# A change to a kernel

A Trainium2 kernel in raw Bass. Each change is traced through the code before it is run; then its result is given, and at the end why.

## The inputs

From the reference program:

~~~python
D_MODEL = 2048
BATCH = 1
SEQ = 256
DEPTH = 2
N_A = DEPTH // 2
N_B = DEPTH - N_A
CHUNK = 128
D_A = D_MODEL
G_A = 16
GD_A = D_A // G_A
N_HEADS = 16
HEAD_DIM = 128
D_B = N_HEADS * HEAD_DIM
BLOCK_Q = 128
D_FF = 5632
CONV_W = 3
EPS = 1e-6
kernel_name = "yoco_gmlp_stickbreaking_hybrid"
_drawn_inputs = setup_inputs
def setup_inputs(seed: int = 0) -> dict:
    key = jax.random.key(seed)
    ks = jax.random.split(key, 24)
    f32 = jnp.float32
    def nrm(k, shape, scale):
        return jax.random.normal(k, shape, f32) * scale
    def gain(k, shape):
        return 1.0 + 0.02 * jax.random.normal(k, shape, f32)
    return {
        "x": jax.random.normal(ks[0], (BATCH, SEQ, D_MODEL), f32),
        "pre_mix_g": gain(ks[1], (DEPTH, D_MODEL)),
        "post_mix_g": gain(ks[2], (DEPTH, D_MODEL)),
        "pre_ffn_g": gain(ks[3], (DEPTH, D_MODEL)),
        "post_ffn_g": gain(ks[4], (DEPTH, D_MODEL)),
        "a_w_in": nrm(ks[5], (N_A, D_MODEL, 2 * D_A), D_MODEL ** -0.5),
        "a_v_norm_g": gain(ks[6], (N_A, D_A)),
        "a_w_spatial": nrm(ks[7], (N_A, G_A, CHUNK, CHUNK), CHUNK ** -0.5),
        "a_b_spatial": gain(ks[8], (N_A, G_A, CHUNK)),
        "a_w_out": nrm(ks[9], (N_A, D_A, D_MODEL), D_A ** -0.5),
        "kv_norm_g": gain(ks[10], (D_MODEL,)),
        "w_k": nrm(ks[11], (D_MODEL, D_B), D_MODEL ** -0.5),
        "w_v": nrm(ks[12], (D_MODEL, D_B), D_MODEL ** -0.5),
        "b_w_q": nrm(ks[13], (N_B, D_MODEL, D_B), D_MODEL ** -0.5),
        "b_w_o": nrm(ks[14], (N_B, D_B, D_MODEL), D_B ** -0.5),
        "ffn_w_up": nrm(ks[15], (DEPTH, D_MODEL, 2 * D_FF), D_MODEL ** -0.5),
        "ffn_conv_w": nrm(ks[16], (DEPTH, CONV_W, 2 * D_FF), CONV_W ** -0.5),
        "ffn_conv_b": nrm(ks[17], (DEPTH, 2 * D_FF), 0.02),
        "ffn_w_down": nrm(ks[18], (DEPTH, D_FF, D_MODEL), D_FF ** -0.5),
    }
def setup_inputs(seed=0):
    import zlib
    import numpy as np
    out = dict(_drawn_inputs(seed))
    spreads = {}
    factors = {'post_ffn_g': 3.572, 'a_v_norm_g': 16.501, 'a_b_spatial': 11.111, 'kv_norm_g': 86.701}
    for name, (base, spread) in spreads.items():
        noise = np.random.default_rng([zlib.crc32(name.encode()), seed]).standard_normal(out[name].shape)
        drawn = base * np.exp(spread * noise) if base else spread * noise
        out[name] = __import__('jax').numpy.asarray(drawn.astype(out[name].dtype))
    for name, factor in factors.items():
        out[name] = (out[name] * factor).astype(out[name].dtype)
    return out
~~~

## The kernel

This version passes the check below. Parts that the changes do not touch are left out, as marked.

~~~python
from contextlib import ExitStack
import concourse.bass as bass
from concourse import mybir
ALU = mybir.AluOpType
ACT = mybir.ActivationFunctionType
AX = mybir.AxisListType
F32 = mybir.dt.float32
F32R = mybir.dt.float32r
P = 128
BLK = 512
UK = 2
RING = 4
EPS = 1e-6
# ... lines 14 to 17 left out
        self.w, self.starts, self.step, self.pairs = w, starts, step, pairs
        self.units = w.shape[0] // (UK * P)
        self.first = before.end if before else 0
        self.block0 = before.block_end if before else 0
        self.end = self.first + 2 * pairs * self.units
        self.block_end = self.block0 + 2 * pairs
    def column(self, i, h):
        return self.starts[h] + i * self.step
    def unit(self, b):
        return self.first + b * self.units
def build_trunk(nc, x, pre_mix_g, post_mix_g, pre_ffn_g, post_ffn_g, a_w_in, a_v_norm_g, a_w_spatial,
                a_b_spatial, a_w_out, kv_norm_g, w_k, w_v, b_w_q, b_w_o, ffn_w_up, ffn_conv_w,
                ffn_conv_b, ffn_w_down, out):
    _, T, D = x.shape
    NH = T // P
    KT = D // P
    G = a_w_spatial.shape[1]
    FF = ffn_w_down.shape[1]
    FT = FF // P
    HEADS = w_k.shape[1] // P
    NB = D // BLK
    TB = BLK // P
    FP = FF // BLK
    TAPS = ffn_conv_w.shape[1]
    PAD = TAPS - 1
    ATT = T + P
    STEPS = HEADS // 2
    LAST = NB - 1
    SCALE = float(P) ** -0.5
    assert T == 2 * P and G == KT and HEADS == KT and a_w_spatial.shape[2] == P
    gate_v = Phase(None, a_w_in[0], (D, D + BLK), 2 * BLK, NB // 2)
    gate_u = Phase(gate_v, a_w_in[0], (0, BLK), 2 * BLK, NB // 2)
# ... lines 50 to 52 left out
    q_in = Phase(down0, b_w_q[0], (0, BLK), 2 * BLK, NB // 2)
    k_in = Phase(q_in, w_k, (0, BLK), 2 * BLK, NB // 2)
# ... lines 55 to 59 left out
    UP, DOWN = (up0, up1), (down0, down1)
    NORMED = (a_out, down0, b_out, down1)
    POST_GAIN = (post_mix_g[0], post_ffn_g[0], post_mix_g[1], post_ffn_g[1])
# ... lines 63 to 67 left out
    def place(name, shape, dtype, start):
        return nc.alloc_sbuf_tensor_at(name, [shape[0], *shape[1:]], dtype, offset=start)
    def sb(name, shape, dtype=F32):
        size = 4
        for n in shape[1:]:
            size *= n
        return place(name, shape, dtype, region(size))
    KB = 1024
    h = sb("h", [P, NH, D])
    raw = sb("raw", [P, RING, UK, BLK])
    w_hi = sb("w_hi", [P, RING, UK, BLK], F32R)
    w_lo = sb("w_lo", [P, RING, UK, BLK], F32R)
    x_at = region(32 * KB)
    x_parts = place("x_parts", [P, KT, 2, T], F32R, x_at)
    mixed = place("mixed", [P, NH, D], F32, x_at)
    post_gain = place("post_gain", [P, D], F32, x_at + 16 * KB)
    att = place("att", [P, HEADS, ATT], F32, x_at)
# ... lines 85 to 91 stand in the diff
    ws_t = place("ws_t", [P, G, P], F32, arena + 64 * KB)
    v_gain = place("v_gain", [P, D], F32, arena + 72 * KB)
    bias_row = place("bias_row", [1, G, P], F32, arena + 72 * KB)
    v_square = place("v_square", [P, G, P], F32, arena + 80 * KB)
    ws_nat = place("ws_nat", [P, G, P], F32, arena + 32 * KB)
# ... lines 97 to 99 left out
    val = place("val", [P, NH, D], F32, arena)
    q_t = place("q_t", [P, HEADS, T], F32, arena + 16 * KB)
    k_t = place("k_t", [P, HEADS, T], F32, arena + 32 * KB)
    kv_parts = place("kv_parts", [P, KT, 2, T], F32R, arena + 48 * KB)
    o_parts = place("o_parts", [P, KT, 2, T], F32R, arena + 48 * KB)
    low = sb("low", [P, TB, T])
# ... lines 106 to 119 stand in the diff
    conv_cols = sb("conv_cols", [P, 2, TAPS + 1, 2 * FT])
    half_neg = sb("half_neg", [P, KT * NH])
    block_sq = sb("block_sq", [P, NH, NB])
# ... lines 123 to 134 stand in the diff
    with ExitStack() as ctx:
        ps = ctx.enter_context(nc.psum_tensor("ps", [P, 8, BLK], F32))
        def sem(name):
            return ctx.enter_context(nc.semaphore(name))
        x_loaded = [sem(f"x_loaded{i}") for i in range(NH)]
# ... lines 140 to 143 left out
        post_gain_loaded = sem("post_gain_loaded")
# ... lines 145 to 147 left out
        spatial_turned = sem("spatial_turned")
        columns_ready = sem("columns_ready")
        ws_ready = sem("ws_ready")
# ... lines 151 to 153 left out
        unit_used = sem("unit_used")
        evacuated = sem("evacuated")
# ... lines 156 to 158 left out
        v_normed = sem("v_normed")
        group_mixed = sem("group_mixed")
# ... lines 161 to 166 stand in the diff
        h_new = sem("h_new")
# ... lines 168 to 174 stand in the diff
        conv_step = sem("conv_step")
        silu_ready = sem("silu_ready")
# ... lines 177 to 187 left out
        stored = sem("stored")
        def token_bank(h_):
            return 2 * h_
        def column_bank(h_, flip=0):
            return 4 * ((h_ + flip) % 2)
        def turned(k):
            if k < 8:
                return ps[:, k, 0:T]
            return ps[:, 4 + (k - 8) // 2, (k % 2) * T:(k % 2 + 1) * T]
        def att_slot(n):
            part = {1: "scores", 2: "softplus", 0: "weights"}.get(n % 4)
# ... lines 199 to 202 left out
        def _(sp):
            def load_pair(ph, i, fresh=False):
                for hb in range(2):
                    for u in range(ph.units):
                        k = hb * ph.units + u
                        if not (fresh and k < RING):
                            sp.wait_ge(unit_split, i * (2 * ph.units) + (ph.first + k - RING + 1))
# ... lines 210 to 212 left out
            for half in range(NH):
                sp.dma_start(h[:, half, :], x[0, half * P:(half + 1) * P, :]).then_inc(x_loaded[half], 16)
            for ph in phases:
                if ph is gate_v:
# ... lines 217 to 226 stand in the diff
            pool.memset(ident[:, :], 0.0).then_inc(constants, 1)
            pool.memset(ones[:, :], 1.0).then_inc(constants, 1)
# ... lines 229 to 232 left out
            pool.affine_select(out=later[:, :], in_=ones[:, :], compare_op=ALU.is_gt, fill=0.0,
                               base=0, pattern=[[-1, P]], channel_multiplier=1).then_inc(constants, 1)
# ... lines 235 to 255 stand in the diff
                pool.wait_ge(v_step, 7 + half)
                if half == 0:
                    pool.wait_ge(v_gain_loaded, 16)
                vh = v_nat[:, half, :, :].rearrange("p g d -> p (g d)")
                pool.tensor_tensor(vh, vh, v_gain[:, :], ALU.mult).then_inc(v_normed, 1)
            pool.wait_ge(v_normed, NH)
            pool.dma_start(bias_row[:, :, :], a_b_spatial).then_inc(bias_loaded, 16)
            for s, ph in enumerate(NORMED):
                if s == 2:
                    pool.wait_ge(weighted, STEPS)
# ... lines 266 to 272 stand in the diff
        def _(act):
            def units(base, a, b):
                for k in range(a, b):
                    slot = k % RING
                    if isinstance(base, int):
                        act.wait_ge(raw_loaded[slot], 16 * ((base + k) // RING + 1))
                    else:
                        act.wait_ge(raw_loaded[slot], base_loads[0] + 16 * (k // RING + 1))
                    if not isinstance(base, int) or base + k >= RING:
                        act.wait_ge(unit_used, base + (k - RING + 1))
                    act.copy(w_hi[:, slot, :, :], raw[:, slot, :, :]).then_inc(unit_hi, 1)
            base_loads = [None]
            def copy_low(ph, block_no, low_no, used, bank, scale=None):
                act.wait_ge(unit_used, used)
                act.wait_ge(evacuated, block_no)
                src = ps[:, bank:bank + TB, T:2 * T]
                ins = act.copy(low[:, :, :], src) if scale is None else act.mul(low[:, :, :], src, scale)
# ... lines 290 to 311 stand in the diff
                    for name in PRE_GAIN[t]:
                        to = kv_parts if name == "kv" else x_parts
                        c = GAIN_AT[name] + k
                        ins = act.activation(to[:, k, HI, :], turned(k), ACT.Copy, scale=gains[:, c:c + 1])
                    ins.then_inc(x_hi_ready, 1)
# ... lines 317 to 319 left out
            act.dma_start(gain_rows[4 * KT:5 * KT, :], kv_norm_g.rearrange("(k p) -> k p", p=P)).then_inc(rows_loaded, 16)
            act.dma_start(gain_rows[5 * KT:6 * KT, :], a_v_norm_g[0].rearrange("(k p) -> k p", p=P)
                          ).then_inc(rows_loaded, 16)
            for layer in range(2):
                r = layer * (TAPS + 1)
                act.dma_start(conv_rows[0:2 * FT, r:r + TAPS, :], ffn_conv_w[layer].rearrange("t (f p) -> f t p", p=P)
                              ).then_inc(rows_loaded, 16)
# ... lines 327 to 351 stand in the diff
                if b == 0:
                    gelu_v(LAST)
# ... lines 354 to 374 left out
            for b in range(1, NB):
                units(a_out.unit(b), 0, RING)
                square(0, b - 1)
                units(a_out.unit(b), RING, U)
# ... lines 379 to 389 stand in the diff
                    act.wait_ge(gated, j)
                act.activation(silu[:, :, :], conv[:, :, :], ACT.Silu).then_inc(silu_ready, 1)
            def ffn_high(layer, i):
                act.wait_ge(gated, i + layer * FP + 1)
                act.copy(g_parts[:, bass.ds(i * TB, TB), HI, :], conv[:, :, :]).then_inc(g_hi_ready, 1)
# ... lines 395 to 435 left out
            for ph in (q_in, k_in):
                for b in range(NB):
# ... lines 438 to 440 left out
                    done, bank = ph.block0 + b - 1, column_bank((b + 1) % 2)
                    scaled = (ph is q_in) or b == 0
                    copy_low(ph, done, None, ph.unit(b), bank, SCALE if scaled else None)
                    units(ph.unit(b), RING, U)
# ... lines 445 to 451 stand in the diff
                    act.wait_ge(att_dve, 5 * (j - 1) + 3)
                act.activation(att_log[:, :, :], ps[:, 4:6, 0:ATT], ACT.Abs).then_inc(att_act, 1)
                act.wait_ge(att_act, 4 * j + 1)
                act.activation(att_log[:, :, :], att_log[:, :, :], ACT.Exp, scale=-1.0).then_inc(att_act, 1)
# ... lines 456 to 461 left out
            for n in range(v_in.units * NB + RING):
# ... lines 463 to 468 left out
                part, j = att_slot(n)
# ... lines 470 to 493 left out
        def _(dve):
            def units(base, a, b):
                for k in range(a, b):
                    slot = k % RING
                    dve.wait_ge(unit_hi, base + (k + 1))
                    dve.tensor_tensor(w_lo[:, slot, :, :], raw[:, slot, :, :], w_hi[:, slot, :, :].bitcast(F32),
                                      ALU.subtract).then_inc(unit_split, 1)
            ordered = [0]
            def link(ins):
                ordered[0] += 1
                ins.then_inc(dve_order, 1)
                dve.wait_ge(dve_order, ordered[0])
            def add_low(to, low_no, bank, scale=None):
                dve.wait_ge(low_copied, low_no)
                src = ps[:, bank:bank + TB, 0:T]
                if scale is None:
                    dve.tensor_tensor(to, src, low[:, :, :], ALU.add).then_inc(evacuated, 1)
# ... lines 511 to 544 stand in the diff
                    for name in PRE_GAIN[t]:
                        to = kv_parts if name == "kv" else x_parts
                        c = GAIN_AT[name] + k
                        ins = dve.scalar_tensor_tensor(out=to[:, k, LO, :], in0=turned(k), scalar=gains[:, c:c + 1],
                                                       in1=to[:, k, HI, :].bitcast(F32),
                                                       op0=ALU.mult, op1=ALU.subtract)
                    ins.then_inc(x_ready, 1)
            link(dve.memset(conv_in[:, :, 0:PAD], 0.0))
            dve.wait_ge(rows_turned, 1)
# ... lines 554 to 566 stand in the diff
                    dve.wait_ge(evacuated, gate_v.block_end)
                dve.tensor_tensor(v_square[:, :, :], v_nat[:, half, :, :], v_nat[:, half, :, :], ALU.mult
                                  ).then_inc(v_step, 1)
            def sum_v(half):
                dve.wait_ge(v_step, 2 * half + 1)
                dve.tensor_reduce(v_sum[:, half, :], v_square[:, :, :], AX.X, ALU.add).then_inc(v_step, 1)
# ... lines 573 to 576 left out
            def norm_v(half):
                dve.wait_ge(v_step, 6)
                dve.tensor_tensor(v_nat[:, half, :, :], v_nat[:, half, :, :],
# ... lines 580 to 586 stand in the diff
            sum_v(0)
            units(gate_u.unit(0), RING + 1, RING + 2)
# ... lines 589 to 630 left out
            for b in range(1, NB):
                units(a_out.unit(b), 0, RING)
                gain_block(0, b - 1)
# ... lines 634 to 646 stand in the diff
                    w = conv_cols[:, layer, tap, bass.ds(tile, 1)]
                    src = conv_in[:, m, tap:tap + T]
# ... lines 649 to 651 left out
                    else:
                        ins = dve.scalar_tensor_tensor(out=conv[:, m, :], in0=src, scalar=w, in1=conv[:, m, :],
                                                       op0=ALU.mult, op1=ALU.add)
                ins.then_inc(conv_step, 1)
            def ffn_block(layer, i, part, base, a, e):
# ... lines 657 to 664 stand in the diff
                units(base, a + RING + 1, a + RING + 2)
# ... lines 666 to 670 left out
                if part:
                    dve.wait_ge(conv_step, ff * 3 + 3)
                    dve.tensor_tensor(conv[:, :, :], conv[:, :, :], silu[:, :, :], ALU.mult).then_inc(gated, 1)
                units(base, a + RING + 3, e)
                if part:
                    dve.wait_ge(g_hi_ready, i + (layer * FP + 1))
                    dve.tensor_tensor(g_parts[:, bass.ds(i * TB, TB), LO, :], conv[:, :, :],
                                      g_parts[:, bass.ds(i * TB, TB), HI, :].bitcast(F32), ALU.subtract
                                      ).then_inc(g_ready, 1)
# ... lines 680 to 686 stand in the diff
                    units(base, 0, RING)
                    ffn_block(layer, i - 1, 1, base, 0, U)
# ... lines 689 to 703 left out
            low_no = NB + 2 * FP
            for ph in (q_in, k_in):
# ... lines 706 to 716 stand in the diff
                if j:
                    dve.wait_ge(summed, j)
                dve.scalar_tensor_tensor(out=att_sp[:, :, :], in0=ps[:, 4:6, 0:ATT], scalar=0.0, in1=att_log[:, :, :],
                                         op0=ALU.max, op1=ALU.add).then_inc(att_dve, 1)
                dve.wait_ge(att_dve, 5 * j + 1)
                dve.tensor_tensor(att_sp[:, :, :], att_sp[:, :, :],
                                  mask[:, :].unsqueeze(1).to_broadcast([P, 2, ATT]), ALU.mult).then_inc(att_dve, 1)
                dve.scalar_tensor_tensor(out=log_beta[:, :, :], in0=ps[:, 4:6, 0:ATT], scalar=0.0,
                                         in1=att_log[:, :, :], op0=ALU.min, op1=ALU.subtract).then_inc(att_dve, 1)
            def att_exponent(j):
# ... lines 727 to 731 left out
                dve.tensor_tensor(att[:, 2 * j:2 * j + 2, :], att_exp[:, :, :],
                                  mask[:, :].unsqueeze(1).to_broadcast([P, 2, ATT]), ALU.mult).then_inc(att_dve, 1)
            for n in range(v_in.units * NB + RING):
# ... lines 735 to 740 stand in the diff
                elif part == "weights":
# ... lines 742 to 752 left out
            for b in range(1, NB):
                units(b_out.unit(b), 0, RING)
                gain_block(2, b - 1)
# ... lines 756 to 766 stand in the diff
                        k = hb * ph.units + u
                        slot = k % RING
                        pe.wait_ge(unit_split, i * (2 * ph.units) + (ph.first + k + 1))
# ... lines 770 to 775 stand in the diff
                                first, last = kt == 0, kt == KT - 1
                                pe.matmul(ps[:, bank + m, :], w_hi[:, slot, kk, m * P:(m + 1) * P],
                                          src[:, kt, :, :].rearrange("p a t -> p (a t)"), start=first, stop=False,
                                          skip_group_check=True)
# ... lines 780 to 785 stand in the diff
                for half in range(NH):
                    t0 = half * P
                    for kk in range(UK):
                        kt = UK * u + kk
                        first, last = kt == 0, kt == UK * ph.units - 1
                        to = ps[:, bank + half, :]
# ... lines 792 to 820 stand in the diff
                c = (r % (TAPS + 1)) * 2 * FT
# ... lines 822 to 837 stand in the diff
            pe.wait_ge(bias_loaded, 16)
            pe.wait_ge(evacuated, gate_u.block_end)
            for g2 in range(G // 2):
# ... lines 841 to 843 left out
                for j in range(4):
                    g, chunk = 2 * g2 + j // 2, j % 2
                    mm = pe.matmul(ps[:, g2, j * P:(j + 1) * P], v_nat[:, chunk, g, :], ws_t[:, g, :],
                                   start=False, stop=(j == 3), skip_group_check=True)
                mm.then_inc(group_mixed, 1)
            pe.wait_ge(group_gated, 4)
            with pe.Fori(0, a_out.pairs) as i:
# ... lines 851 to 870 stand in the diff
                        hd = 2 * j + a
                        pe.matmul(ps[:, 4 + a, 0:T], k_t[:, hd, 0:P], q_t[:, hd, :], start=True, stop=True)
                        mm = pe.matmul(ps[:, 4 + a, T:ATT], k_t[:, hd, P:T], q_t[:, hd, P:T], start=True, stop=True)
                    mm.then_inc(scored, 1)
                def sum_later(j):
                    pe.wait_ge(att_dve, 5 * j + 2)
                    if j:
                        pe.wait_ge(att_dve, 5 * (j - 1) + 4)
                    for a in range(2):
                        pe.matmul(ps[:, 6 + a, 0:ATT], later[:, :], att_sp[:, a, :], start=True, stop=False,
                                  skip_group_check=True)
                        mm = pe.matmul(ps[:, 6 + a, P:T], ones[:, :], att_sp[:, a, T:ATT], start=False, stop=True,
                                       skip_group_check=True)
                    mm.then_inc(summed, 1)
                for n in range(v_in.units * NB):
                    hb, u = n // v_in.units % 2, n % v_in.units
                    pe.wait_ge(unit_split, v_in.first + n + 1)
# ... lines 888 to 897 stand in the diff
                    for a in range(2):
# ... lines 899 to 901 left out
                        mm = pe.matmul(ps[:, j, a * T + P:(a + 1) * T], val[:, 1, hd * P:(hd + 1) * P],
                                       att[:, hd, T:ATT], start=False, stop=True, skip_group_check=True)
                    mm.then_inc(weighted, 1)
# ... lines 905 to 924 left out
~~~

## The check

Each version is built for the chip and then run in the instruction-level simulator with its race detector on. The run must end, and the outputs must be finite and agree with the reference within bounds. A version can fail by a data race, a semaphore race, a deadlock, NaN or inf, wrong values, a read of memory that it has not written, or a refusal by the build. The simulator fills memory that was never written with NaN and refuses most reads of bytes that still belong to an earlier tile.

## Change 1, to the kernel above

~~~diff
--- before.py
+++ after.py
@@ -85,7 +85,6 @@
     log_beta = place("log_beta", [P, 2, ATT], F32, x_at + 24 * KB)
     att_exp = place("att_exp", [P, 2, ATT], F32, x_at + 27 * KB)
     arena = region(FT * 2 * T * 4)
-    hn = place("hn", [P, NH, D], F32, arena)
     u_t = place("u_t", [P, KT, T], F32, arena)
     v_nat = place("v_nat", [P, NH, G, P], F32, arena + 16 * KB)
     mix_parts = place("mix_parts", [P, KT, 2, T], F32R, arena + 32 * KB)
@@ -106,14 +105,19 @@
     conv_in = sb("conv_in", [P, TB, PAD + T])
     conv_at = region(TB * T * 4)
     conv = place("conv", [P, TB, T], F32, conv_at)
+    v_sum = place("v_sum", [P, NH, G], F32, conv_at + KB)
+    v_mean = place("v_mean", [P, NH, G], F32, conv_at + KB + 128)
+    v_scale = place("v_scale", [P, NH, G], F32, conv_at + KB + 256)
     att_sp = place("att_sp", [P, 2, ATT], F32, conv_at)
     silu_at = region(TB * T * 4)
     silu = place("silu", [P, TB, T], F32, silu_at)
     att_log = place("att_log", [P, 2, ATT], F32, silu_at)
+    diag = place("diag", [P, NH, P], F32, conv_at)
     junk = place("junk", [P, NH, BLK], F32, silu_at)
     ident = sb("ident", [P, P])
     later = sb("later", [P, P])
     ones = sb("ones", [P, P])
+    row_scale = sb("row_scale", [P, T])
     mask = sb("mask", [P, ATT])
     NGAIN = 6 * KT
     gains = sb("gains", [P, NGAIN])
@@ -123,12 +127,10 @@
     post_sum = sb("post_sum", [P, NH])
     post_mean = sb("post_mean", [P, NH])
     post_scale = sb("post_scale", [P, NH])
+    stream_sq = sb("stream_sq", [P, NH, NB])
     pre_sum = sb("pre_sum", [P, NH])
     pre_mean = sb("pre_mean", [P, NH])
     pre_scale = sb("pre_scale", [P, NH])
-    v_sum = sb("v_sum", [P, NH, G])
-    v_mean = sb("v_mean", [P, NH, G])
-    v_scale = sb("v_scale", [P, NH, G])
     assert at["next"] <= nc.sbuf_usable_end, at["next"] - nc.sbuf_usable_end
     GAIN_AT = {"mix0": 0, "mix1": KT, "ffn0": 2 * KT, "ffn1": 3 * KT, "kv": 4 * KT}
     PRE_GAIN = (("mix0",), ("ffn0",), ("mix1", "kv"), ("ffn1",))
@@ -161,6 +163,7 @@
         group_gated = sem("group_gated")
         group_hi = sem("group_hi")
         group_ready = sem("group_ready")
+        half_done = sem("half_done")
         squared = sem("squared")
         post_meaned = sem("post_meaned")
         post_scaled = sem("post_scaled")
@@ -168,7 +171,10 @@
         pre_squared = sem("pre_squared")
         pre_meaned = sem("pre_meaned")
         pre_scaled = sem("pre_scaled")
-        hn_ready = sem("hn_ready")
+        diag_ready = sem("diag_ready")
+        row_spread = sem("row_spread")
+        row_ready = sem("row_ready")
+        combined = sem("combined")
         x_turned = sem("x_turned")
         x_hi_ready = sem("x_hi_ready")
         x_ready = sem("x_ready")
@@ -217,10 +223,12 @@
                     load_pair(ph, 0, fresh=True)
                 with sp.Fori(1 if ph is gate_v else 0, ph.pairs) as i:
                     load_pair(ph, i)
-            for half in range(NH):
-                sp.wait_ge(h_new, NH * (len(NORMED) - 1) + half + 1)
-                sp.dma_start(out[0, half * P:(half + 1) * P, :], h[:, half, :]).then_inc(stored, 16)
-            sp.wait_ge(stored, 16 * NH)
+            for c in range(NB):
+                for half in range(NH):
+                    sp.wait_ge(h_new, NH * NB * (len(NORMED) - 1) + NH * c + half + 1)
+                    sp.dma_start(out[0, half * P:(half + 1) * P, c * BLK:(c + 1) * BLK],
+                                 h[:, half, c * BLK:(c + 1) * BLK]).then_inc(stored, 16)
+            sp.wait_ge(stored, 16 * NH * NB)
         @block.gpsimd
         def _(pool):
             pool.memset(half_neg[:, :], -0.5).then_inc(constants, 1)
@@ -235,21 +243,19 @@
             for c in (0, T):
                 pool.affine_select(out=mask[:, c:c + P], in_=mask[:, c:c + P], compare_op=ALU.is_gt, fill=0.0,
                                    base=0, pattern=[[1, P]], channel_multiplier=-1).then_inc(constants, 1)
+            def rsqrt(to, of, n, ready, done, count):
+                pool.wait_ge(ready, count)
+                pool.tensor_tensor(to, of, half_neg[:, 0:n], ALU.pow).then_inc(done, 1)
+            def pre_rsqrt(t):
+                rsqrt(pre_scale[:, :], pre_mean[:, :], NH, pre_meaned, pre_scaled, t + 1)
+            def load_post_gain(s):
+                pool.dma_start(post_gain[:, :], POST_GAIN[s].unsqueeze(0).to_broadcast([P, D])
+                               ).then_inc(post_gain_loaded, 16)
+            pre_rsqrt(0)
             pool.wait_ge(spatial_loaded, 16)
             pool.affine_select(out=ws_nat[:, :, :], in_=ws_nat[:, :, :], compare_op=ALU.is_ge, fill=0.0,
                                base=0, pattern=[[0, G], [-1, P]], channel_multiplier=1).then_inc(spatial_masked, 1)
             pool.dma_start(v_gain[:, :], a_v_norm_g[0:1, :].to_broadcast([P, D])).then_inc(v_gain_loaded, 16)
-            def rsqrt(to, of, n, ready, done, count):
-                pool.wait_ge(ready, count)
-                pool.tensor_tensor(to, of, half_neg[:, 0:n], ALU.pow).then_inc(done, 1)
-            def pre_rsqrt(t):
-                for half in range(NH):
-                    rsqrt(pre_scale[:, half:half + 1], pre_mean[:, half:half + 1], 1,
-                          pre_meaned, pre_scaled, NH * t + half + 1)
-            def load_post_gain(s):
-                pool.dma_start(post_gain[:, :], POST_GAIN[s].unsqueeze(0).to_broadcast([P, D])
-                               ).then_inc(post_gain_loaded, 16)
-            pre_rsqrt(0)
             rsqrt(v_scale[:, :, :].rearrange("p a g -> p (a g)"), v_mean[:, :, :].rearrange("p a g -> p (a g)"),
                   NH * G, v_step, v_step, 5)
             for half in range(NH):
@@ -266,7 +272,9 @@
                 else:
                     pool.wait_ge(unit_used, ph.first)
                 load_post_gain(s)
-                rsqrt(post_scale[:, :], post_mean[:, :], NH, post_meaned, post_scaled, s + 1)
+                for half in range(NH):
+                    rsqrt(post_scale[:, half:half + 1], post_mean[:, half:half + 1], 1,
+                          post_meaned, post_scaled, NH * s + half + 1)
                 if s + 1 < len(NORMED):
                     pre_rsqrt(s + 1)
         @block.scalar
@@ -290,22 +298,28 @@
                 ins.then_inc(low_copied, 1)
             def square(s, b):
                 ph = NORMED[s]
-                act.wait_ge(unit_used, ph.unit(b + 1))
-                if NB * s + b:
-                    act.wait_ge(squared, NB * s + b)
                 bank = token_bank(b % 2)
+                if s + b:
+                    act.wait_ge(squared, NH * (NB * s + b))
                 for half in range(NH):
-                    last = act.activation(junk[:, half, :], ps[:, bank + half, :], ACT.Square,
-                                          accum_out=block_sq[:, half, b:b + 1])
-                last.then_inc(squared, 1)
-            def pre_square(t):
+                    if half == 0:
+                        act.wait_ge(half_done, NB * s + b + 1)
+                    else:
+                        act.wait_ge(unit_used, ph.unit(b + 1))
+                    act.activation(junk[:, half, :], ps[:, bank + half, :], ACT.Square,
+                                   accum_out=block_sq[:, half, b:b + 1]).then_inc(squared, 1)
+            def square_stream(t, c):
+                if t:
+                    act.wait_ge(h_new, NH * (NB * (t - 1) + c + 1))
+                    act.wait_ge(squared, NH * NB * t)
+                if t + c:
+                    act.wait_ge(pre_squared, NB * t + c)
                 for half in range(NH):
                     if t == 0:
                         act.wait_ge(x_loaded[half], 16)
-                    else:
-                        act.wait_ge(h_new, NH * (t - 1) + half + 1)
-                    act.activation(hn[:, half, :], h[:, half, :], ACT.Square,
-                                   accum_out=pre_sum[:, half:half + 1]).then_inc(pre_squared, 1)
+                    last = act.activation(junk[:, half, :], h[:, half, c * BLK:(c + 1) * BLK], ACT.Square,
+                                          accum_out=stream_sq[:, half, c:c + 1])
+                last.then_inc(pre_squared, 1)
             def x_high(t, tiles):
                 for k in tiles:
                     act.wait_ge(x_turned, KT * t + (k + 1 if k < 8 else k // 2 * 2 + 2))
@@ -327,25 +341,37 @@
                 act.dma_start(conv_rows[0:2 * FT, r + TAPS, :], ffn_conv_b[layer].rearrange("(f p) -> f p", p=P)
                               ).then_inc(rows_loaded, 16)
             act.dma_start(ws_nat[:, :, :], a_w_spatial[0].rearrange("g t s -> t g s")).then_inc(spatial_loaded, 16)
-            act.wait_ge(spatial_turned, 1)
-            act.copy(ws_t[:, :, :].rearrange("p (b g) s -> p b (g s)", b=4), ps[:, 0:4, :]).then_inc(ws_ready, 1)
-            pre_square(0)
+            def turn_and_split(t, ph):
+                for c in range(NB - 1):
+                    x_high(t, range(c * TB, (c + 1) * TB))
+                    square_stream(t, c)
+                square_stream(t, NB - 1)
+                units(ph.first, RING, RING + 2)
+                x_high(t, range((NB - 1) * TB, KT))
+                units(ph.first, RING + 2, ph.units)
             units(0, 0, RING)
-            x_high(0, range(KT))
+            turn_and_split(0, gate_v)
             def gelu_v(b):
                 act.wait_ge(unit_used, gate_v.unit(b + 1))
+                act.wait_ge(pre_scaled, 1)
                 bank = token_bank(b % 2)
-                act.activation(v_nat[:, :, b * TB:(b + 1) * TB, :].rearrange("p a g d -> p a (g d)"),
-                               ps[:, bank:bank + NH, :], ACT.Gelu_apprx_tanh).then_inc(evacuated, 1)
+                for half in range(NH):
+                    last = act.activation(v_nat[:, half, b * TB:(b + 1) * TB, :].rearrange("p g d -> p (g d)"),
+                                          ps[:, bank + half, :], ACT.Gelu_apprx_tanh,
+                                          scale=pre_scale[:, half:half + 1])
+                last.then_inc(evacuated, 1)
             def gelu_u(b):
-                act.wait_ge(evacuated, gate_u.block0 + b + 1)
+                act.wait_ge(combined, b + 1)
                 tiles = u_t[:, b * TB:(b + 1) * TB, :]
                 act.activation(tiles, tiles, ACT.Gelu_apprx_tanh).then_inc(u_ready, 1)
             U = gate_v.units
-            for b in range(NB):
-                units(gate_v.unit(b), RING if b == 0 else 0, RING)
-                if b:
-                    gelu_v(b - 1)
+            for b in range(1, NB):
+                units(gate_v.unit(b), 0, RING)
+                gelu_v(b - 1)
+                if b == 2:
+                    act.wait_ge(spatial_turned, 1)
+                    act.copy(ws_t[:, :, :].rearrange("p (b g) s -> p b (g s)", b=4), ps[:, 4:8, :]
+                             ).then_inc(ws_ready, 1)
                 units(gate_v.unit(b), RING, U)
             for b in range(NB):
                 units(gate_u.unit(b), 0, RING)
@@ -379,11 +405,7 @@
             def after_normed(s, nxt):
                 units(nxt.first, 0, RING)
                 square(s, LAST)
-                pre_square(s + 1)
-                x_high(s + 1, range(0, 8))
-                for u in range(RING, nxt.units):
-                    units(nxt.first, u, u + 1)
-                    x_high(s + 1, range(2 * u, 2 * u + 2))
+                turn_and_split(s + 1, nxt)
             def ffn_gate_silu(ff_block, j):
                 act.wait_ge(conv_step, 3 * ff_block + 3)
                 if not isinstance(j, int) or j:
@@ -445,7 +467,10 @@
             def copy_value(b):
                 act.wait_ge(unit_used, v_in.unit(b + 1))
                 bank = token_bank(b % 2)
-                act.copy(val[:, :, b * BLK:(b + 1) * BLK], ps[:, bank:bank + NH, :]).then_inc(evacuated, 1)
+                for half in range(NH):
+                    last = act.activation(val[:, half, b * BLK:(b + 1) * BLK], ps[:, bank + half, :], ACT.Copy,
+                                          scale=pre_scale[:, half:half + 1])
+                last.then_inc(evacuated, 1)
             def att_softplus_1(j):
                 act.wait_ge(scored, j + 1)
                 if j:
@@ -511,34 +536,59 @@
                 else:
                     dve.scalar_tensor_tensor(out=to, in0=src, scalar=scale, in1=low[:, :, :],
                                              op0=ALU.mult, op1=ALU.add).then_inc(evacuated, 1)
+            def scale_tokens(to, block_no, low_no):
+                dve.wait_ge(evacuated, block_no + 1)
+                dve.tensor_tensor(to, to, row_scale[:, :].unsqueeze(1).to_broadcast([P, TB, T]), ALU.mult
+                                  ).then_inc(combined, 1)
             def gain_block(s, b):
-                dve.wait_ge(squared, NB * s + b + 1)
                 dve.wait_ge(post_gain_loaded, 16 * (s + 1))
                 bank = token_bank(b % 2)
                 for half in range(NH):
+                    dve.wait_ge(squared, NH * (NB * s + b) + half + 1)
                     last = dve.tensor_tensor(mixed[:, half, b * BLK:(b + 1) * BLK], ps[:, bank + half, :],
                                              post_gain[:, b * BLK:(b + 1) * BLK], ALU.mult)
                 last.then_inc(evacuated, 1)
             def post_norm(s):
-                link(dve.tensor_reduce(post_sum[:, :], block_sq[:, :, :], AX.X, ALU.add))
-                dve.tensor_scalar(post_mean[:, :], post_sum[:, :], 1.0 / D, EPS, ALU.mult, ALU.add
-                                  ).then_inc(post_meaned, 1)
+                for half in range(NH):
+                    dve.wait_ge(squared, NH * (NB * s + LAST) + half + 1)
+                    link(dve.tensor_reduce(post_sum[:, half:half + 1], block_sq[:, half, :], AX.X, ALU.add))
+                    dve.tensor_scalar(post_mean[:, half:half + 1], post_sum[:, half:half + 1], 1.0 / D, EPS,
+                                      ALU.mult, ALU.add).then_inc(post_meaned, 1)
                 gain_block(s, LAST)
-                dve.wait_ge(post_scaled, s + 1)
-                dve.wait_ge(evacuated, NORMED[s].block_end)
+            def update_stream(s, c):
                 for half in range(NH):
-                    dve.scalar_tensor_tensor(out=h[:, half, :], in0=mixed[:, half, :],
-                                             scalar=post_scale[:, half:half + 1], in1=h[:, half, :],
+                    if c == 0:
+                        dve.wait_ge(post_scaled, NH * s + half + 1)
+                        dve.wait_ge(evacuated, NORMED[s].block_end)
+                    hc = h[:, half, c * BLK:(c + 1) * BLK]
+                    dve.scalar_tensor_tensor(out=hc, in0=mixed[:, half, c * BLK:(c + 1) * BLK],
+                                             scalar=post_scale[:, half:half + 1], in1=hc,
                                              op0=ALU.mult, op1=ALU.add).then_inc(h_new, 1)
-            def pre_norm(t):
+            def pre_means(t):
+                dve.wait_ge(pre_squared, NB * (t + 1))
+                link(dve.tensor_reduce(pre_sum[:, :], stream_sq[:, :, :], AX.X, ALU.add))
+                dve.tensor_scalar(pre_mean[:, :], pre_sum[:, :], 1.0 / D, EPS, ALU.mult, ALU.add
+                                  ).then_inc(pre_meaned, 1)
+            def pre_diagonals(t):
+                dve.wait_ge(pre_scaled, t + 1)
                 for half in range(NH):
-                    dve.wait_ge(pre_squared, NH * t + half + 1)
-                    dve.tensor_scalar(pre_mean[:, half:half + 1], pre_sum[:, half:half + 1], 1.0 / D, EPS,
-                                      ALU.mult, ALU.add).then_inc(pre_meaned, 1)
-                for half in range(NH):
-                    dve.wait_ge(pre_scaled, NH * t + half + 1)
-                    dve.tensor_scalar(hn[:, half, :], h[:, half, :], pre_scale[:, half:half + 1], None, ALU.mult
-                                      ).then_inc(hn_ready, 1)
+                    last = dve.tensor_scalar(diag[:, half, :], ident[:, :], pre_scale[:, half:half + 1], None, ALU.mult)
+                last.then_inc(diag_ready, 1)
+            def turn_and_split(t, ph):
+                for c in range(NB - 1):
+                    if t:
+                        update_stream(t - 1, c)
+                    x_low(t, range(c * TB, (c + 1) * TB))
+                if t:
+                    update_stream(t - 1, NB - 1)
+                units(ph.first, RING, RING + 2)
+                pre_means(t)
+                x_low(t, range((NB - 1) * TB, KT))
+                pre_diagonals(t)
+                units(ph.first, RING + 2, ph.units)
+            def copy_row_scale(t):
+                dve.wait_ge(row_spread, t + 1)
+                dve.tensor_copy(row_scale[:, :], ps[:, 4, 0:T]).then_inc(row_ready, 1)
             def x_low(t, tiles):
                 for k in tiles:
                     dve.wait_ge(x_hi_ready, KT * t + (k + 1 if k < 8 else k // 2 * 2 + 2))
@@ -554,13 +604,14 @@
             dve.tensor_copy(gains[:, :], ps[:, 6, 0:NGAIN]).then_inc(columns_ready, 1)
             dve.tensor_copy(conv_cols[:, :, :, :].rearrange("p l t f -> p l (t f)"),
                             ps[:, 4:6, 0:(TAPS + 1) * 2 * FT]).then_inc(columns_ready, 1)
-            pre_norm(0)
             units(0, 0, RING)
             dve.wait_ge(columns_ready, 2)
-            x_low(0, range(KT))
+            turn_and_split(0, gate_v)
             U = gate_v.units
-            units(0, RING, U)
-            for b in range(1, NB):
+            units(gate_v.unit(1), 0, 2)
+            copy_row_scale(0)
+            units(gate_v.unit(1), 2, U)
+            for b in range(2, NB):
                 units(gate_v.unit(b), 0, U)
             def square_v(half):
                 if half == 0:
@@ -580,7 +631,9 @@
                                   v_scale[:, half, :].unsqueeze(2).to_broadcast([P, G, P]), ALU.mult
                                   ).then_inc(v_step, 1)
             def add_u(b):
-                add_low(u_t[:, b * TB:(b + 1) * TB, :], b + 1, column_bank(b % 2, 1))
+                to = u_t[:, b * TB:(b + 1) * TB, :]
+                add_low(to, b + 1, column_bank(b % 2, 1))
+                scale_tokens(to, gate_u.block0 + b, b + 1)
             units(gate_u.unit(0), 0, RING)
             square_v(0)
             units(gate_u.unit(0), RING, RING + 1)
@@ -634,13 +687,8 @@
                 units(a_out.unit(b), RING, U)
             def after_normed(s, nxt):
                 units(nxt.first, 0, RING)
-                dve.wait_ge(squared, NB * (s + 1))
                 post_norm(s)
-                pre_norm(s + 1)
-                x_low(s + 1, range(0, 8))
-                for u in range(RING, nxt.units):
-                    units(nxt.first, u, u + 1)
-                    x_low(s + 1, range(2 * u, 2 * u + 2))
+                turn_and_split(s + 1, nxt)
             def ffn_taps(layer, i, part, tap, ff_block):
                 for m in range(TB):
                     tile = i * TB + (part * FT + m)
@@ -657,8 +705,9 @@
                 ff = i * 2 + (2 * FP * layer + part)
                 low_no = i * 2 + (2 * FP * layer + part + NB + 2 * NB * layer + 1)
                 add_low(conv_in[:, :, PAD:PAD + T], low_no, column_bank(part))
+                scale_tokens(conv_in[:, :, PAD:PAD + T], i * 2 + (UP[layer].block0 + part), low_no)
                 units(base, a + RING, a + RING + 1)
-                dve.wait_ge(evacuated, i * 2 + (UP[layer].block0 + part + 1))
+                dve.wait_ge(combined, low_no)
                 if part:
                     dve.wait_ge(silu_ready, i + (layer * FP + 1))
                 ffn_taps(layer, i, part, 2, ff)
@@ -680,7 +729,9 @@
             def ffn_up(layer, s):
                 ph = UP[layer]
                 after_normed(s, ph)
-                units(ph.first, U, U + RING)
+                units(ph.first, U, U + 2)
+                copy_row_scale(s + 1)
+                units(ph.first, U + 2, U + RING)
                 ffn_block(layer, 0, 0, ph.first, U, 2 * U)
                 with dve.Fori(1, ph.pairs) as i:
                     base = i * (2 * U) + ph.first
@@ -706,11 +757,15 @@
                 for b in range(NB):
                     if ph is q_in and b == 0:
                         continue
-                    units(ph.unit(b), 0, RING)
+                    units(ph.unit(b), 0, 2)
+                    if low_no == NB + 2 * FP:
+                        copy_row_scale(2)
+                    units(ph.unit(b), 2, RING)
                     low_no += 1
                     to, c = (q_t, (b - 1) % NB) if (ph is q_in or b == 0) else (k_t, b - 1)
-                    add_low(to[:, c * TB:(c + 1) * TB, :], low_no, column_bank((b + 1) % 2),
-                            SCALE if to is q_t else None)
+                    to_block = to[:, c * TB:(c + 1) * TB, :]
+                    add_low(to_block, low_no, column_bank((b + 1) % 2), SCALE if to is q_t else None)
+                    scale_tokens(to_block, ph.block0 + b - 1, low_no)
                     units(ph.unit(b), RING, U)
             def att_softplus(j):
                 dve.wait_ge(att_act, 4 * j + 3)
@@ -735,6 +790,7 @@
                 units(v_in.first, n, n + 1)
                 if n == RING - 1:
                     add_low(k_t[:, LAST * TB:(LAST + 1) * TB, :], low_no + 1, column_bank(1))
+                    scale_tokens(k_t[:, LAST * TB:(LAST + 1) * TB, :], k_in.block_end - 1, low_no + 1)
                 part, j = att_slot(n)
                 if part == "softplus":
                     att_softplus(j)
@@ -756,11 +812,12 @@
                 units(b_out.unit(b), RING, U)
             ffn_up(1, 2)
             ffn_down(1, 3)
-            dve.wait_ge(squared, NB * len(NORMED))
             post_norm(3)
+            for c in range(NB):
+                update_stream(3, c)
         @block.tensor
         def _(pe):
-            def columns_out(ph, i, src, ready, first_ready, flip=0):
+            def columns_out(ph, i, src, ready, first_ready, flip=0, t=None):
                 for hb in range(2):
                     bank = column_bank(hb, flip)
                     for u in range(ph.units):
@@ -770,6 +827,8 @@
                         pe.wait_ge(ready, first_ready + UK * u + UK)
                         if u == 0:
                             pe.wait_ge(evacuated, i * 2 + (ph.block0 + hb - 1))
+                            if t is not None and hb:
+                                pe.wait_ge(row_ready, t + 1)
                         for m in range(TB):
                             for kk in range(UK):
                                 kt = UK * u + kk
@@ -780,6 +839,8 @@
                                 mm = pe.matmul(ps[:, bank + m, 0:T], w_lo[:, slot, kk, m * P:(m + 1) * P],
                                                src[:, kt, HI, :], start=False, stop=last, skip_group_check=True)
                         mm.then_inc(unit_used, 1)
+                        if t is not None and hb == 0:
+                            turn_rest(t, u)
             def tokens_out_unit(ph, i, hb, u, src, bank):
                 k = hb * ph.units + u
                 slot = k % RING
@@ -792,29 +853,47 @@
                         pe.matmul(to, src[:, kt, HI, t0:t0 + P], w_hi[:, slot, kk, :], start=first, stop=False)
                         pe.matmul(to, src[:, kt, HI, t0:t0 + P], w_lo[:, slot, kk, :], start=False, stop=False)
                         mm = pe.matmul(to, src[:, kt, LO, t0:t0 + P], w_hi[:, slot, kk, :], start=False, stop=last)
+                    if half == 0 and last and ph in NORMED:
+                        mm.then_inc(half_done, 1)
                 mm.then_inc(unit_used, 1)
-            def tokens_out(ph, i, src, ready, count, gap=2):
+            def tokens_out(ph, i, src, ready, count, t=None):
                 for hb in range(2):
                     for u in range(ph.units):
                         pe.wait_ge(unit_split, i * (2 * ph.units) + (ph.first + hb * ph.units + u + 1))
                         pe.wait_ge(ready, count(u))
-                        if u == 0 and not (ph is gate_v and isinstance(i, int) and i == 0):
-                            pe.wait_ge(evacuated, i * 2 + (ph.block0 + hb + 1 - gap))
+                        if u == 0 and t != 0:
+                            pe.wait_ge(evacuated, i * 2 + (ph.block0 + hb - 1))
                         tokens_out_unit(ph, i, hb, u, src, token_bank(hb))
-            def turn_x(t):
-                def turn(k, half):
-                    tr = pe.transpose(turned(k)[:, half * P:(half + 1) * P], hn[:, half, k * P:(k + 1) * P], ident[:, :])
-                    return tr
-                pe.wait_ge(hn_ready, NH * t + 1)
-                for k in range(8):
-                    turn(k, 0)
-                pe.wait_ge(hn_ready, NH * t + 2)
-                for k in range(8):
-                    turn(k, 1).then_inc(x_turned, 1)
-                for k in range(8, KT):
-                    pe.wait_ge(x_ready, KT * t + 4 + (k - 8) // 2 + 1)
-                    turn(k, 0)
-                    turn(k, 1).then_inc(x_turned, 1)
+                        if t is not None and hb == 0:
+                            turn_rest(t, u)
+            def turn(t, tiles):
+                for k in tiles:
+                    if k % TB == 0:
+                        if t:
+                            pe.wait_ge(h_new, NH * (NB * (t - 1) + k // TB + 1))
+                        else:
+                            pe.wait_ge(x_loaded[0], 16)
+                            pe.wait_ge(x_loaded[1], 16)
+                    if k >= 8:
+                        pe.wait_ge(x_ready, KT * t + 4 + (k - 8) // 2 + 1)
+                    for half in range(NH):
+                        tr = pe.transpose(turned(k)[:, half * P:(half + 1) * P], h[:, half, k * P:(k + 1) * P],
+                                          ident[:, :])
+                    tr.then_inc(x_turned, 1)
+            def turn_rest(t, u):
+                if u == 1:
+                    turn(t, range(8, 12))
+                if u == 3:
+                    turn(t, range(12, KT))
+                if u == 5:
+                    pe.wait_ge(diag_ready, t + 1)
+                    for half in range(NH):
+                        mm = pe.matmul(ps[:, 4, half * P:(half + 1) * P], ones[:, :], diag[:, half, :],
+                                       start=True, stop=True)
+                    mm.then_inc(row_spread, 1)
+            def turn_first(t):
+                turn(t, range(0, 8))
+                pe.wait_ge(x_ready, KT * t + 4)
             pe.wait_ge(constants, 8)
             pe.wait_ge(rows_loaded, 16 * 8)
             for r in range(2 * (TAPS + 1)):
@@ -822,16 +901,17 @@
                 pe.transpose(ps[:, 4 + r // (TAPS + 1), c:c + 2 * FT], conv_rows[0:2 * FT, r, :],
                              ident[0:2 * FT, 0:2 * FT])
             pe.transpose(ps[:, 6, 0:NGAIN], gain_rows[0:NGAIN, :], ident[0:NGAIN, 0:NGAIN]).then_inc(rows_turned, 1)
+            pe.wait_ge(columns_ready, 2)
+            turn_first(0)
+            tokens_out(gate_v, 0, x_parts, x_ready, lambda u: UK * u + UK, t=0)
             pe.wait_ge(spatial_masked, 1)
+            pe.wait_ge(row_ready, 1)
             for g in range(G):
-                tr = pe.transpose(ps[:, g // 4, (g % 4) * P:(g % 4 + 1) * P], ws_nat[:, g, :], ident[:, :])
+                tr = pe.transpose(ps[:, 4 + g // 4, (g % 4) * P:(g % 4 + 1) * P], ws_nat[:, g, :], ident[:, :])
             tr.then_inc(spatial_turned, 1)
-            pe.wait_ge(columns_ready, 2)
-            pe.wait_ge(ws_ready, 1)
-            turn_x(0)
-            tokens_out(gate_v, 0, x_parts, x_ready, lambda u: UK * u + UK)
             with pe.Fori(1, gate_v.pairs) as i:
                 tokens_out(gate_v, i, x_parts, x_ready, lambda u: UK * u + UK)
+            pe.wait_ge(ws_ready, 1)
             with pe.Fori(0, gate_u.pairs) as i:
                 columns_out(gate_u, i, x_parts, x_ready, 0, flip=1)
             pe.wait_ge(v_normed, NH)
@@ -851,20 +931,22 @@
                 tokens_out(a_out, i, mix_parts, group_ready, lambda u: u + 1)
             for layer in range(2):
                 t = 1 + 2 * layer
-                turn_x(t)
-                with pe.Fori(0, FP) as i:
+                turn_first(t)
+                columns_out(UP[layer], 0, x_parts, x_ready, KT * t, t=t)
+                with pe.Fori(1, FP) as i:
                     columns_out(UP[layer], i, x_parts, x_ready, KT * t)
                 with pe.Fori(0, DOWN[layer].pairs) as i:
                     tokens_out(DOWN[layer], i, g_parts, g_ready, lambda u: layer * FP + (UK * u + 1) // TB + 1)
                 if layer == 1:
                     break
-                turn_x(2)
-                with pe.Fori(0, q_in.pairs) as i:
+                turn_first(2)
+                columns_out(q_in, 0, x_parts, x_ready, KT * 2, t=2)
+                with pe.Fori(1, q_in.pairs) as i:
                     columns_out(q_in, i, x_parts, x_ready, KT * 2)
                 with pe.Fori(0, k_in.pairs) as i:
                     columns_out(k_in, i, kv_parts, x_ready, KT * 2)
                 def score(j):
-                    pe.wait_ge(evacuated, k_in.block_end)
+                    pe.wait_ge(combined, NB + 2 * FP + 2 * NB)
                     if j:
                         pe.wait_ge(att_dve, 5 * (j - 1) + 3)
                     for a in range(2):
@@ -888,10 +970,11 @@
                     if u == 0:
                         pe.wait_ge(evacuated, v_in.block0 + n // v_in.units - 1)
                     tokens_out_unit(v_in, 0, hb, u, kv_parts, token_bank(hb))
-                    if n % 4 == 3:
-                        sum_later(n // 4)
+                    if n % 4 == 0 and n:
+                        sum_later(n // 4 - 1)
                     if n % 4 == 0:
                         score(n // 4)
+                sum_later(STEPS - 1)
                 pe.wait_ge(evacuated, v_in.block_end)
                 pe.wait_ge(att_dve, 5 * STEPS)
                 for j in range(STEPS):
~~~

### Trace

1. The diff in order.
- `hn` is dropped from the arena.
- `v_sum`, `v_mean`, `v_scale` move to `conv_at + KB`; `diag` goes at `conv_at`; `row_scale` and `stream_sq` are new.
- Semaphores: `half_done`, `diag_ready`, `row_spread`, `row_ready`, `combined` replace `hn_ready`.
- SP stores per 512-column block on `h_new`, which now counts `NH * NB` per norm.
- Pool: `pre_rsqrt(0)` moves before the spatial mask; post rsqrt is per half.
- ACT: `square` per half, `square_stream`, `turn_and_split`, token scales on `gelu_v` and `copy_value`, `ws_t` copied from banks 4 to 7.
- DVE: `scale_tokens`, per-half `gain_block`, `update_stream` per block, `pre_means`, `pre_diagonals`, `turn_and_split`, `copy_row_scale`.
- PE: transposes of `h` itself, tiles 8 to 15 and the diagonal matmul inside block 0, spatial transposes later, `sum_later` shifted.

2. Space. `h`, `raw`, `w_hi`, `w_lo` are 65536 bytes; `x_at` 32768; arena 90112; `low` 4096; `conv_in` 4128; `conv` and `silu` 8192; `ident`, `later`, `ones` 1536; `row_scale` 1024; `mask` 1536; `gains` 384; `conv_cols` 2816; `half_neg` and `block_sq` 160; small statistics about 80. The sum is 212368 against about 208 KiB usable, by the Trainium skill's SBUF page. Padding and the omitted allocations are unseen. Net growth is 672 bytes. Printed lines show no overflow.

3. Does `diag` hit the v statistics? `diag` is 2*128*4 = 1024 bytes, so it ends at `conv_at + KB`, where `v_sum` starts. Disjoint. `conv` covers both, but `ffn_taps` first writes it after `copy_row_scale`, which waits `row_spread`, so PE has read `diag`.

4. PSUM at t = 0. `turn_first(0)` fills banks 0 to 7 with tiles 0 to 7, after `pe.wait_ge(columns_ready, 2)`. It then waits `x_ready >= 4`, freeing banks 0 to 3. Block 0 writes banks 0 and 1. At u = 1, tile 8 goes into bank 4 after `x_ready >= 5`; tile 10 waits 6, tile 12 waits 7, tile 14 waits 8. At u = 5 PE has waited `x_ready >= 12`, so bank 4 is free for the row matmul. The spatial transposes into 4 to 7 wait `row_ready`, and `gate_u`, starting at bank 4, waits `ws_ready`. No collision is found.

5. Deadlock at t = 0? PE units 0 to 3 need splits 1 to 4, made before `turn_and_split`. Units 4 and 5 are split before tiles 12 to 15 are copied, and those tiles were turned at u = 3. PE at u = 5 waits `diag_ready`; DVE reaches `pre_diagonals` after `pre_means` (`pre_squared >= 4`), and Pool's `pre_rsqrt(0)` now comes before the spatial wait. `copy_row_scale(0)` comes after two splits of block 1, whose `w_hi` copies ACT makes before `gelu_v(0)`. The order closes.

6. `half_done`. It rises once per block, on the last K step of half 0, in `NORMED` phases only. `square(s, b)` waits `NB * s + b + 1`. Half 0 reads bank `bank` while PE writes `bank + 1`, a different bank. `gain_block` waits `NH * (NB * s + b) + half + 1`, so DVE follows ACT bank by bank. Counts agree: block (1, 0) waits 9 and 10, after 8 increments from s = 0.

7. `combined`. For `gate_u` it reaches NB = 4; for up block i, part, the wait is `low_no = 2i + part + 5` in layer 0, one increment per `scale_tokens`. After q and k it is `NB + 2 * FP + 2 * NB`, the value in `score`. These agree.

8. Now t = 1, DVE `turn_and_split(1, up0)`: `update_stream(0, 0)`, `x_low(1, 0..3)`, `update_stream(0, 1)`, `x_low(1, 4..7)`, `update_stream(0, 2)`, and so on. `update_stream` reads `mixed`. Does `x_low` write over it? Both `x_parts` and `mixed` are placed at `x_at`. `mixed[:, 0, :]` is bytes 0 to 8K and `mixed[:, 1, :]` is 8K to 16K. A tile k of `x_parts` is 2*256*4 = 2 KiB at 2K*k, HI first, LO second.

9. Bytes by hand. `update_stream(0, 0)` reads 0 to 2K and 8K to 10K, both intact, and raises `h_new` to 2. PE turns tiles 0 to 3 (`h_new >= 2`). ACT `x_high` writes the HI parts and DVE `x_low` the LO parts of tiles 0 to 3: bytes 0 to 8K, all of `mixed[:, 0, :]`. Then `update_stream(0, 1)`, half 0, reads `mixed[:, 0, 512:1024]`, bytes 2K to 4K, which is now tile 1. Half 1 reads 10K to 12K, still intact. For c = 2, half 0 reads 4K to 6K (tile 2) and half 1 reads 12K to 14K (tile 6, written by `x_low(1, 4..7)`). For c = 3, both halves read overwritten tiles 3 and 7. So `h` takes split inputs in place of block output, on every schedule.

10. Is that read ordered after the writes? ACT's HI writes are: `x_low` waits `x_hi_ready` before DVE goes on. The LO writes are DVE's own. `x_low` ends with `ins.then_inc(x_ready, 1)`, and DVE never waits `x_ready`. For c = 1 `update_stream` has no wait at all, since the waits stand under `if c == 0`. Could some other wait imply it? DVE's waits for tiles 2 and 3 are on `x_hi_ready`, raised by ACT after `x_turned`; PE's turns of tiles 0 to 7 wait only `h_new`. None depends on the tile 1 LO write. So bytes 3K to 4K are written by DVE and then read by DVE with no semaphore between.

11. Does one queue close it? The Trainium skill's VectorE page says the drain does not make a same-engine read-after-write safe and asks for a semaphore, although one intervening op removed the stale read as measured. Here the `x_low` of tiles 2 and 3 intervene, so a chip might read the new bytes, but that is no semaphore order. The kernel's own code waits in such cases, as `link` and `dve.wait_ge(att_dve, 5 * j + 1)` show.

12. Remaining places. `junk` before `square(0, 0)` is ordered through `pre_scaled` in `gelu_v`. `sum_later(j)` now issues at PE's n = 4j + 4, after DVE's softplus (n = 4j + 6 in DVE's own loop, which runs ahead of PE), and the last one follows the loop. `post_gain` at 16K to 24K meets tiles 8 to 11 only after `gain_block`'s reads. No second fault is found.

13. Weighing. The aliasing of `mixed` under a block-wise stream update is certain from t = 1 on. It brings an unordered DVE write and read of the same bytes, met at `update_stream(0, 1)` while the simulation runs, and wrong values that would show only when outputs are compared. With the race detector on, the data race is forecast to be met first; if same-engine order is accepted there, the result would be wrong values.

Verdict before the run: it fails with a data race (chance of passing: 3 in 100).

### Result

The version failed with a data race.

~~~text
RaceCondition: Single-core race (core 0)
READ(mixed_54) without proper synchronization with prior op WRITE(x_parts_53) which is DVE instruction #171, but this READ is only synchronized with DVE instructions through #169.
Prior Instruction I-4493 : DVE TensorScalarPtr wait:S[x_hi_ready]>=18 out=[dt.float32r@x_parts_53_set+768:[[8192, 128], [1, 256]]] in=[dt.float32@ps_set+512:[[4096, 128], [1, 256]], dt.float32@gains_91_set+33:[[96, 128], [1, 1]], dt.float32@x_parts_53_set+512:[[8192, 128], [1, 256]]] op0=AluOpType.mult reverse0=False op1=AluOpType.subtract reverse1=False apply_transpose=False is_tensor_scalar_addr=False is_scalar_tensor_tensor=True is_tensor_tensor_scan=False negate_second_output=False  update:S[x_ready]++1
Current Instruction I-4498 : DVE TensorScalarPtr out=[dt.float32@h_49_set+512:[[4096, 128], [1, 512]]] in=[dt.float32@mixed_54_set+512:[[4096, 128], [1, 512]], dt.float32@post_scale_97_set:[[2, 128], [1, 1]], dt.float32@h_49_set+512:[[4096, 128], [1, 512]]] op0=AluOpType.mult reverse0=False op1=AluOpType.add reverse1=False apply_transpose=False is_tensor_scalar_addr=False is_scalar_tensor_tensor=True is_tensor_tensor_scan=False negate_second_output=False  update:S[h_new]++1
~~~

## Trying a fix

Steps 8 to 10 found it: I-4493 writes LO of tile 1, DVE #171, and I-4498 reads it as mixed+512, synchronized only through #169. A wait would order wrong values; each unread 512-column block must instead lie beyond the tiles already written, so storage must be block-major.

~~~diff
--- before.py
+++ after.py
@@ -80,6 +80,6 @@
     x_at = region(32 * KB)
     x_parts = place("x_parts", [P, KT, 2, T], F32R, x_at)
-    mixed = place("mixed", [P, NH, D], F32, x_at)
-    post_gain = place("post_gain", [P, D], F32, x_at + 16 * KB)
+    mixed = place("mixed", [P, NB, NH, BLK], F32, x_at + 16 * KB)
+    post_gain = place("post_gain", [P, D], F32, x_at)
     att = place("att", [P, HEADS, ATT], F32, x_at)
     log_beta = place("log_beta", [P, 2, ATT], F32, x_at + 24 * KB)
@@ -546,5 +546,5 @@
                 for half in range(NH):
                     dve.wait_ge(squared, NH * (NB * s + b) + half + 1)
-                    last = dve.tensor_tensor(mixed[:, half, b * BLK:(b + 1) * BLK], ps[:, bank + half, :],
+                    last = dve.tensor_tensor(mixed[:, b, half, :], ps[:, bank + half, :],
                                              post_gain[:, b * BLK:(b + 1) * BLK], ALU.mult)
                 last.then_inc(evacuated, 1)
@@ -562,5 +562,5 @@
                         dve.wait_ge(evacuated, NORMED[s].block_end)
                     hc = h[:, half, c * BLK:(c + 1) * BLK]
-                    dve.scalar_tensor_tensor(out=hc, in0=mixed[:, half, c * BLK:(c + 1) * BLK],
+                    dve.scalar_tensor_tensor(out=hc, in0=mixed[:, c, half, :],
                                              scalar=post_scale[:, half:half + 1], in1=hc,
                                              op0=ALU.mult, op1=ALU.add).then_inc(h_new, 1)
~~~

Block c of mixed now takes 16K + 4K*c to 20K + 4K*c, while the tiles split before block c is read end at 8K*c, at most 24K against 28K. post_gain at 0 to 8K is overwritten only after h_new, hence after every gain_block. Blocks 2 and 3 now meet log_beta and att_exp, but post_gain_loaded follows weighted and so all attention work. No space is added. The remaining risk is a second fault hidden in the large change or in left-out lines. Chance of passing: 82 in 100.

The patched version passed the check.

The pass bears out that, with the new placement, no block of `mixed` is overwritten before it is read; blocks 0 to 3 still share bytes with tiles 8 to 15, which are written later. It tests the three edits together, and the patched version was not run on a chip. The patch cures the fault, keeps the block-wise interleaving and gives up nothing. The cause's "so storage must be block-major" is too strong: running every `update_stream` before the first `x_low`, with the first `turn` of PE (and so ACT's `x_high`) also waiting for the last `h_new` of the norm, would also do, at the loss of the interleaving. Moving the DVE calls alone would not, since `x_high` follows the `h_new` of block 0 and writes the HI part of tile 1 over block 1. The printed lines show no other place to mend.

## Why change 1 failed

The rule that decides the case comes from the message: a DVE read needs synchronisation with an earlier DVE write of the same bytes, and queue order is not enough.

The old kernel finished every read of `mixed` before `hn_ready` let the transposes start.

A chip would be harmed too: by the code, even perfect ordering feeds split inputs into `h` (not run).

The trace in hindsight. The forecast was right, and steps 8 to 10 decided it. The result settles step 13's doubt about the checker: same-queue order on DVE, with other instructions between, does not count as synchronisation. The space sum of step 2, 212368, left padding and omitted allocations open; the version reached simulation, so it built. Step 12's slot numbers for `sum_later` rest partly on left-out lines of `att_slot`. The trace named no second fault beyond the wrong values from the same overlap, which the patched version's layout removes, and its pass shows none.

To carry over. When a whole-tensor update is cut into blocks interleaved with writes to a buffer that shares bytes with its source, compare the byte range of each write with the blocks not yet read, and look for a semaphore even between instructions of one engine.
